# A change to a kernel

A Trainium2 kernel in raw Bass. Each change is traced through the code before it is run; then its result is given, and at the end why.

## The inputs

From the reference program:

~~~python
D_MODEL = 1024
BATCH = 1
SEQ = 1024
DEPTH = 2
DEC_BATCH = 8
DEC_SEQ = 4
PAST_LEN = 2048
PAGE_SIZE = 128
N_EVEN = (DEPTH + 1) // 2
N_ODD = DEPTH // 2
EPS = 1e-6
A_HEAD_DIM = 64
A_HEADS_PER_GROUP = 4
A_GROUPS = ((128, 1), (512, 4), (2048, 16))
A_N_GROUPS = len(A_GROUPS)
A_HEADS = A_N_GROUPS * A_HEADS_PER_GROUP
A_OUT = A_HEADS_PER_GROUP * A_HEAD_DIM
A_QKV = 3 * A_HEADS * A_HEAD_DIM
A_BLOCK = 128
A_SCALE = A_HEAD_DIM ** -0.5
N_BUCKETS = 32
BUCKET_MAX_DIST = 2048
B_HEAD_DIM = 64
B_HEADS = 12
B_WIDTH = B_HEADS * B_HEAD_DIM
DECAY_LORA = 64
AAA_LORA = 64
GATE_LORA = 160
B_COLS = 3 * B_WIDTH + DECAY_LORA + AAA_LORA + GATE_LORA
E_COLS = A_QKV + B_COLS
MIX_WIDTH = A_OUT + B_WIDTH
LNX_EPS = 64e-5
C_EXPAND = 128
C_HEADS = D_MODEL // C_EXPAND
C_FDIM = C_HEADS * C_EXPAND
C_VDIM_HEAD = D_MODEL // C_HEADS
C_COLS = 2 * C_FDIM + 2 * D_MODEL
C_CHUNK = 64
D_FF = 4 * D_MODEL
kernel_name = 'hybrid_dilated_rwkv7_hgrn2_step'
~~~

The reference program's inputs, by name, type and shape:

~~~text
x_prompt: float32 [1, 1024, 1024]
x_sample: float32 [8, 4, 1024]
cache_a0: float32 [1, 8, 128, 2, 4, 64]
cache_a1: float32 [1, 8, 512, 2, 4, 64]
cache_a2: float32 [1, 8, 2048, 2, 4, 64]
state_b_shift: float32 [1, 8, 2592]
state_b_wkv: float32 [1, 8, 12, 64, 64]
state_c: float32 [1, 8, 8, 128, 128]
rel_bias: float32 [32, 12]
norm_mix: float32 [2, 1024]
norm_mlp: float32 [2, 1024]
norm_final: float32 [1024]
e_w_in: float32 [1, 1024, 4896]
e_mu: float32 [1, 2592]
e_w0: float32 [1, 768]
e_w2: float32 [1, 64, 768]
e_a0: float32 [1, 768]
e_a2: float32 [1, 64, 768]
e_g2: float32 [1, 160, 768]
e_k_k: float32 [1, 768]
e_k_a: float32 [1, 768]
e_r_k: float32 [1, 12, 64]
e_lnx_w: float32 [1, 768]
e_lnx_b: float32 [1, 768]
e_w_out: float32 [1, 1024, 1024]
c_w_in: float32 [1, 1024, 4096]
c_lb_raw: float32 [2, 1024]
c_norm: float32 [1, 1024]
c_w_out: float32 [1, 1024, 1024]
mlp_up: float32 [2, 1024, 4096]
mlp_down: float32 [2, 4096, 1024]
~~~

## The kernel

This version passes the check below. Parts that the changes do not touch are left out, as marked.

~~~python
from contextlib import ExitStack, contextmanager
import numpy as np
import concourse.bass as bass
from concourse import mybir
F32 = mybir.dt.float32
F32R = mybir.dt.float32r
BF16 = mybir.dt.bfloat16
U8 = mybir.dt.uint8
ALU = mybir.AluOpType
ACT = mybir.ActivationFunctionType
AX = mybir.AxisListType
P = 128
D = 1024
KC = D // P
SEQ = 1024
NSEQ, DSEQ = 8, 4
NS = NSEQ * DSEQ
T = SEQ + NS
NT = 3
TC = T // NT
# ... lines 21 to 24 left out
        self.sem, self.known, self.count = sem, known, 0
# ... lines 26 to 29 left out
    def step(self, label=None):
        self.count += 1
        if label is not None:
            assert label not in self.inside or self.base is None, label
            if self.base is None:
                self.known[label] = (0, self.count, 0, 1)
            else:
                self.inside.append(label)
                self.known[label] = (self.base, self.count - self.base, self.known.get(label, (0, 0, 1, 1))[2],
                                     self.rounds)
        return 1
    @contextmanager
    def loop(self, engine, rounds, first=0):
# ... lines 43 to 55 left out
        self.steps = {name: Steps(ctx.enter_context(nc.semaphore(f"{name}_done")), known)
                      for name in ("pe", "act", "dve", "pool")}
        self.pe_done, self.act_done, self.dve_done, self.pool_done = (s.sem for s in self.steps.values())
    def value(self, label, i=None, lag=0):
        if label not in self.known:
            return 1
        base, place, per, rounds = self.known[label]
        if per == 0:
            return base + place
        if i is None:
            return base + (rounds - 1 - lag) * per + place
        if isinstance(i, int):
            return base + (i - lag) * per + place
        assert base + place - lag * per > 0 or base == 0, label
        return i * per + (base + place - lag * per)
    def sem(self, label):
        return self.steps[label.split(".")[0]].sem
    def at(self, label, i=None, lag=0):
        return self.sem(label), self.value(label, i, lag)
    def before(self, label, i=None):
# ... lines 76 to 82 left out
W_SLOTS = 3
# ... lines 84 to 88 left out
ARENA = CONST + 9216
# ... lines 90 to 93 left out
HALF, HALF_LOWER, MASKS = 21, 27, 28
VEC = {}
# ... lines 96 to 105 left out
class Kernel:
    def __init__(self, nc, ctx, io, known):
        self.nc, self.ctx, self.io = nc, ctx, io
        self.plan = Plan(nc, ctx, known)
# ... lines 110 to 121 left out
        self.ident = self.at("ident", [P, P], F32, o); o += 512
        self.ones = self.at("ones", [P, P], F32, o); o += 512
        self.half_ones = self.at("half_ones", [P, P], F32, o); o += 512
        self.masks = self.at("masks", [P, MASKS, P], U8, o); o += MASKS * P
        self.masks_in = self.at("masks_in", [P, MASKS, P], F32, ARENA + 57472)
        self.seq_mask = self.at("seq_mask", [2 * NS, NSEQ], F32, o); o += NSEQ * 4
        self.ident2 = self.at("ident2", [P, 64], F32, o); o += 256
        self.last_rows = self.at("last_rows", [P, 9 * 21], F32, o); o += 9 * 21 * 4
        self.one_less_ka = self.at("one_less_ka", [P, 6], F32, o); o += 24
        self.shift = self.at("shift", [P, 8 * 21], F32, o); o += 8 * 21 * 4
        assert o <= ARENA, o - ARENA
        self.x = self.at("x", [P, KC, T], F32, X_AT)
        self.psum = ctx.enter_context(nc.psum_tensor("psum", [P, 8, 512], F32))
# ... lines 135 to 137 left out
    def at(self, name, shape, dtype, offset):
        size = {F32: 4, F32R: 4, BF16: 2, U8: 1}[dtype]
        for n in shape[1:]:
            size *= n
        assert offset % 4 == 0 and offset + size <= 229368, (name, offset + size - 229368)
        return self.nc.alloc_sbuf_tensor_at(name, shape, dtype, offset=offset, align_bytes=4)
    def sem(self, name):
        if name not in self.dma_sems:
            self.dma_sems[name] = self.ctx.enter_context(self.nc.semaphore(name))
        return self.dma_sems[name]
    def column(self, name, c, lo=0, hi=P):
        n = VEC[name][0] + c
        return self.vec[lo:hi, n:n + 1]
    def level(self, n, w=None):
        mask = self.masks[:, HALF + n].rearrange("p (w t) -> p w t", w=2)
# ... lines 153 to 155 left out
    def near(self):
        return self.masks[:, HALF_LOWER, 0:64].unsqueeze(1).broadcast_to([P, 4, 64])
    def known_alias(self, name, label):
        self.plan.known[name] = self.plan.known[label]
        for s in self.plan.steps.values():
            if s.base is not None and label in s.inside:
                s.inside.append(name)
# ... lines 163 to 174 stand in the diff
        hi, lo = (w.rearrange("p k c -> p (k c)") for w in (slots or self.slots)[slot])
        pool.wait_ge(self.sem("w_loaded"), (n + 1) * 16)
        s = plan.steps["pool"]
        pool.tensor_tensor(hi, raw, self.zeros, ALU.add).then_inc(s.sem, s.step())
        pool.wait_ge(s.sem, n * 2 + self.pool_first + 1)
        pool.tensor_tensor(lo, raw, hi.bitcast(F32), ALU.subtract).then_inc(s.sem, s.step())
    def weight_ready(self, pe, n):
        pe.wait_ge(self.plan.steps["pool"].sem, (n + 1) * 2 + self.pool_first)
    def product(self, pe, slot, bank, c, acts=None, ks=range(KC), start=True, stop=True):
        out = self.psum[:, bank, 0:TC]
        cols = slice(c * TC, (c + 1) * TC)
        w_hi, w_lo = self.slots[slot]
        hi, lo = acts or self.acts[0]
        for k in ks:
            for m, (w, h) in enumerate(((w_hi, hi), (w_hi, lo), (w_lo, hi))):
                last = pe.matmul(out, w[:, k, :], h[:, k, cols], start=(start and k == ks[0] and m == 0),
                                 stop=(stop and k == ks[-1] and m == 2))
        return last
class Norm:
    STEPS, LATE = KC * NT, 12
    def __init__(self, K, name, gain, ready, free, act, scratch):
        self.K, self.n, self.gain, self.ready, self.free = K, name, gain, ready, free
        self.hi, self.lo = K.acts[act]
        self.sq = K.at(f"{name}_sq", [P, 4, TC], F32, scratch)
        self.acc = K.at(f"{name}_acc", [P, NT, TC], F32, scratch + 16 * TC)
        self.rstd = K.at(f"{name}_rstd", [P, NT, TC], F32, scratch + 28 * TC)
        self.h = K.at(f"{name}_h", [P, 4, TC], F32, scratch + 40 * TC)
    def cols(self, t):
        c = t // KC
        return slice(c * TC, (c + 1) * TC)
    def act_square(self, act, t):
        K, n, at = self.K, self.n, self.K.plan.at
        s = K.plan.steps["act"]
        c, k = divmod(t, KC)
        act.wait_ge(*self.ready(c, k))
        if t == 0:
            for label in self.free:
                act.wait_ge(*at(label))
        if k == 0:
            dst = self.acc[:, c]
        else:
            dst = self.sq[:, t % 4]
            if t >= 5:
                act.wait_ge(*at(f"dve.{n}.acc{t - 4 if (t - 4) % KC else t - 5}"))
        act.activation(dst, K.x[:, k, self.cols(t)], ACT.Square).then_inc(s.sem, s.step(f"act.{n}.sq{t}"))
    def act_root(self, act, c):
        K, n, at = self.K, self.n, self.K.plan.at
# ... lines 222 to 227 left out
    def act_high(self, act, t):
        K, n, at = self.K, self.n, self.K.plan.at
        s = K.plan.steps["act"]
        act.wait_ge(*at(f"dve.{n}.h{t}"))
        act.activation(self.hi[:, t % KC, self.cols(t)], self.h[:, t % 4], ACT.Copy).then_inc(s.sem, s.step(f"act.{n}.hi{t}"))
# ... lines 233 to 242 left out
    def dve_sum(self, dve, t):
        K, n, at = self.K, self.n, self.K.plan.at
# ... lines 245 to 248 left out
        dve.wait_ge(*at(f"act.{n}.sq{t}"))
        if k > 1:
            dve.wait_ge(*at(f"dve.{n}.acc{t - 1}"))
        dve.tensor_tensor(self.acc[:, c], self.acc[:, c], self.sq[:, t % 4], ALU.add).then_inc(s.sem, s.step(f"dve.{n}.acc{t}"))
    def dve_scale(self, dve, t):
        K, n, at = self.K, self.n, self.K.plan.at
# ... lines 255 to 257 left out
        if t >= 4:
            dve.wait_ge(*at(f"dve.{n}.lo{t - 4}"))
        dve.scalar_tensor_tensor(out=self.h[:, t % 4], in0=K.x[:, k, self.cols(t)], scalar=K.column(self.gain, k),
                                 in1=self.rstd[:, c], op0=ALU.mult, op1=ALU.mult).then_inc(s.sem, s.step(f"dve.{n}.h{t}"))
    def dve_low(self, dve, t):
        K, n, at = self.K, self.n, self.K.plan.at
        s = K.plan.steps["dve"]
        k, cols = t % KC, self.cols(t)
        dve.wait_ge(*at(f"act.{n}.hi{t}"))
        dve.tensor_tensor(self.lo[:, k, cols], self.h[:, t % 4], self.hi[:, k, cols].bitcast(F32), ALU.subtract)\
            .then_inc(s.sem, s.step(f"dve.{n}.lo{t}"))
# ... lines 269 to 277 left out
    def pe_sum(self, pe, c):
        K, n, at = self.K, self.n, self.K.plan.at
        s = K.plan.steps["pe"]
        pe.wait_ge(*at(f"dve.{n}.acc{KC * c + KC - 1}"))
        if c == 2:
            pe.wait_ge(*at(f"act.{n}.ln0"))
        pe.matmul(K.psum[:, 6 + c % 2, 0:TC], K.ones[:, :], self.acc[:, c], start=True, stop=True)\
            .then_inc(s.sem, s.step(f"pe.{n}.sum{c}"))
    def end(self):
        return f"dve.{self.n}.lo{self.STEPS - 1}"
# ... lines 288 to 313 stand in the diff
            if t >= a + 2:
                self.dve_low(dve, t - 2)
        self.dve_low(dve, b - 2)
        self.dve_low(dve, b - 1)
class FinalNorm(Norm):
    def __init__(self, K, name, gain, ready, free, act, scratch):
        super().__init__(K, name, gain, ready, free, act, scratch)
# ... lines 321 to 323 left out
    def dve_late(self, dve, t):
        K, n, at = self.K, self.n, self.K.plan.at
# ... lines 326 to 328 left out
        c, k = divmod(t, KC)
# ... lines 330 to 334 left out
    def store(self, sp):
        K, n = self.K, self.n
        for t in range(0, self.STEPS, 2):
            sp.wait_ge(*K.plan.at(f"dve.{n}.y{t + 1}"))
            sp.dma_start(K.io["y"][:, t % KC:t % KC + 2, self.cols(t)], self.y[:, t % 8:t % 8 + 2])\
                .then_inc(K.sem(f"y_stored{t // 2 % 4}"), 16)
        for b in range(4):
            sp.wait_ge(K.sem(f"y_stored{b}"), 3 * 16)
class Ahead:
    def __init__(self, K, name, gain, out, act):
        self.K, self.n, self.gain, self.out = K, name, gain, out
        self.hi, self.lo = K.acts[act]
        self.rstd = K.at(f"{name}_rstd", [P, NT, TC], F32, LEFT + 2 * W_TILE)
        self.sq = K.at(f"{name}_sq", [P, 2, TC], F32, LEFT + 2 * W_TILE + WIDE)
        self.acc = K.at(f"{name}_acc", [P, NT, TC], F32, LEFT + 2 * W_TILE + WIDE + 8 * TC)
    def act(self, act):
        K, n, at = self.K, self.n, self.K.plan.at
        s = K.plan.steps["act"]
        def square(k, c):
            m = NT * k + c
            if k == 0:
                dst = self.acc[:, c]
            else:
                dst = self.sq[:, m % 2]
                if m >= NT + 2:
                    act.wait_ge(*at(f"dve.{n}.acc{m - 2}"))
            act.activation(dst, K.x[:, k, c * TC:(c + 1) * TC], ACT.Square).then_inc(s.sem, s.step(f"act.{n}.sq{m}"))
# ... lines 362 to 383 left out
    def low(self, dve, k, c=None):
        K, n, at = self.K, self.n, self.K.plan.at
        s = K.plan.steps["dve"]
        cols = slice(0, T) if c is None else slice(c * TC, (c + 1) * TC)
        name = f"{k}" if c is None else f"{k}.{c}"
        dve.wait_ge(*at(f"act.{n}.hi{name}"))
        dve.scalar_tensor_tensor(out=self.lo[:, k, cols], in0=K.x[:, k, cols], scalar=K.column(self.gain, k),
                                 in1=self.hi[:, k, cols].bitcast(F32), op0=ALU.mult, op1=ALU.subtract)\
            .then_inc(s.sem, s.step(f"dve.{n}.lo{name}"))
    def add(self, dve, k):
        K, n, at = self.K, self.n, self.K.plan.at
        s = K.plan.steps["dve"]
        for c in range(NT):
            m = NT * k + c
            dve.wait_ge(*at(f"act.{n}.sq{m}"))
            if k > 1:
                dve.wait_ge(*at(f"dve.{n}.acc{m - NT}"))
# ... lines 401 to 416 left out
    def pe_sum(self, pe):
        K, n, at = self.K, self.n, self.K.plan.at
        s = K.plan.steps["pe"]
        pe.wait_ge(*at(f"dve.{n}.acc{NT * KC - 1}"))
        for c in range(NT):
            if c == 2:
                pe.wait_ge(*at(f"act.{n}.ln0"))
            pe.matmul(K.psum[:, 6 + c % 2, 0:TC], K.ones[:, :], self.acc[:, c], start=True, stop=True)\
                .then_inc(s.sem, s.step(f"pe.{n}.sum{c}"))
    def wait_chunk(self, pe, c):
        at = self.K.plan.at
        pe.wait_ge(*at(f"dve.{self.n}.lo{KC - 2}"))
        pe.wait_ge(*at(f"dve.{self.n}.lo{KC - 1}.{c}"))
class MLP:
    GROUPS, RING, CHUNKS = FF_TILES // 2, 6, 30
    def __init__(self, K, name, w0, norm, after, act):
        self.K, self.n, self.w0, self.norm, self.after = K, name, w0, norm, after
        self.hi, self.lo = K.acts[act]
# ... lines 435 to 492 left out
        K, n, plan = self.K, self.n, self.K.plan
# ... lines 494 to 539 left out
    def act(self, act):
        K, n, plan = self.K, self.n, self.K.plan
        s = plan.steps["act"]
        def do(section, p, what, g, i, chunk):
# ... lines 544 to 561 left out
            for m in range(2 * NT):
# ... lines 563 to 565 left out
                if m >= 2:
                    act.wait_ge(plan.dve_done, plan.value(f"dve.{here}.lo{(m - 2) // NT}.{(m - 2) % NT}", i))
# ... lines 568 to 572 left out
    def dve(self, dve):
        K, n, plan = self.K, self.n, self.K.plan
        s = plan.steps["dve"]
        def do(section, p, what, g, i, chunk):
            here = f"{n}.{section}{p}"
            if what == "up":
                def low(m):
# ... lines 580 to 583 left out
                    dve.tensor_tensor(self.u_lo[:, 2 * g + j, cols], self.u[:, m % 2],
                                      self.u_hi[:, 2 * g + j, cols].bitcast(F32), ALU.subtract)\
                        .then_inc(s.sem, s.step(f"dve.{here}.lo{j}.{c}"))
                for m in range(2 * NT):
# ... lines 588 to 590 left out
                    if section == "head" and j == 0:
                        dve.wait_ge(*plan.at(f"act.{self.norm.n}.rms{c}"))
# ... lines 593 to 619 left out
    def ready(self, c, k):
        return self.K.plan.at(f"dve.{self.n}.tail2.add{k}.{c}")
# ... lines 622 to 640 left out
        K = self.K
# ... lines 642 to 650 left out
class Setup:
    def act(self, act, K):
        io, plan = K.io, K.plan
# ... lines 654 to 663 stand in the diff
        act.wait_ge(plan.dve_done, plan.value("dve.setup.shift"))
        act.activation(K.derived[:, 32:48], K.derived[:, 32:48], ACT.Exp).then_inc(s.sem, s.step("act.setup.exp"))
    def dve(self, dve, K):
        plan = K.plan
        s = plan.steps["dve"]
        d = K.derived
        dve.memset(K.ones[:, :], 1.0).then_inc(s.sem, s.step())
        dve.memset(d[:, 0:1], EPS).then_inc(s.sem, s.step())
        dve.memset(d[:, 1:2], 0.0).then_inc(s.sem, s.step("dve.setup.zero"))
        dve.wait_ge(K.sem("vec_loaded"), 16)
    def dve_masks(self, dve, K):
        plan = K.plan
        s = plan.steps["dve"]
        d = K.derived
        dve.wait_ge(K.sem("constants_loaded"), 6 * 16)
        dve.tensor_copy(K.masks[:], K.masks_in[:]).then_inc(s.sem, s.step("dve.setup.masks"))
        lo, hi = (K.vec[:, VEC[n][0]:VEC[n][0] + KC] for n in ("lb0", "lb1"))
        dve.tensor_tensor(d[:, 48:56], lo, hi, ALU.max).then_inc(s.sem, s.step("dve.setup.max"))
        dve.wait_ge(plan.dve_done, plan.value("dve.setup.max"))
        dve.tensor_tensor(d[:, 32:40], lo, d[:, 48:56], ALU.subtract).then_inc(s.sem, s.step())
        dve.tensor_tensor(d[:, 40:48], hi, d[:, 48:56], ALU.subtract).then_inc(s.sem, s.step("dve.setup.shift"))
        dve.wait_ge(plan.act_done, plan.value("act.setup.exp"))
        dve.tensor_tensor(d[:, 48:56], d[:, 32:40], d[:, 40:48], ALU.add).then_inc(s.sem, s.step("dve.setup.sum"))
        dve.wait_ge(plan.dve_done, plan.value("dve.setup.sum"))
        dve.reciprocal(d[:, 56:64], d[:, 48:56]).then_inc(s.sem, s.step("dve.setup.rec"))
        dve.wait_ge(plan.dve_done, plan.value("dve.setup.rec"))
        dve.tensor_tensor(d[:, 8:16], d[:, 40:48], d[:, 56:64], ALU.mult).then_inc(s.sem, s.step("dve.setup.lb"))
        dve.wait_ge(plan.dve_done, plan.value("dve.setup.lb"))
        dve.tensor_scalar(d[:, 16:24], d[:, 8:16], -1.0, 1.0, ALU.mult, ALU.add)\
            .then_inc(s.sem, s.step("dve.setup.end"))
HEADS_A, HD, WINDOW = 4, 64, 128
DILATION = (1, 4, 16)
# ... lines 696 to 698 left out
REL = 3 * P - 1
def unit(ap, u):
    return ap[:, u * P:(u + 1) * P]
class MixA:
    def __init__(self, K, w0, norm, low_rank):
        self.K, self.w0, self.norm, self.low_rank = K, w0, norm, low_rank
# ... lines 705 to 716 left out
        self.rel = put("rel", 76160, [4, 3, REL])
# ... lines 718 to 722 left out
    def bank(self, g, j):
        return j % 6 if g == 0 else j % 3
# ... lines 725 to 734 left out
    def bias_pe(self, pe):
        K, plan = self.K, self.K.plan
# ... lines 737 to 740 left out
        last.then_inc(plan.steps["pe"].sem, plan.steps["pe"].step("pe.A.rel"))
    def bias_dve(self, dve):
        K, plan = self.K, self.K.plan
        dve.wait_ge(plan.pe_done, plan.value("pe.A.rel"))
        dve.wait_ge(K.sem("rel_loaded"), 48)
        for g in range(3):
            dve.tensor_tensor(self.rel[:, g], self.rel[:, g], K.psum[0:4, 3 + g, 0:REL], ALU.add)\
                .then_inc(plan.steps["dve"].sem, plan.steps["dve"].step(f"dve.A.rel{g}"))
    def bias_act(self, act):
        K, plan = self.K, self.K.plan
        loaded = K.sem("rel_loaded")
# ... lines 752 to 759 stand in the diff
                      bass.AP(rel.tensor, rel.offset, [[0, P], [4 * REL, 3], [1, 4 * REL]])).then_inc(K.sem("rel_stored"), 16)
    def bias_load(self, act, g):
        K = self.K
        rows = K.io["bias_rows"]
        src = bass.AP(rows.tensor, rows.offset + g * P * 4 * REL + P - 1,
                      [[4 * REL - 1, P], [REL, HEADS_A], [1, 2 * P]])
        act.dma_start(self.bias[:], src).then_inc(K.sem("bias_loaded"), 16)
    def project(self, pe, g, j):
        K, plan = self.K, self.K.plan
# ... lines 769 to 778 stand in the diff
        elif g:
# ... lines 780 to 786 stand in the diff
        n, c = self.order(g)[j]
        if g == 2 and j == 0:
            act.wait_ge(K.sem("kv_stored0"), 64)
        act.wait_ge(plan.pe_done, plan.value(f"pe.A{g}.in{n}.{c}"))
        qkv = self.qkv[g % 2]
        r, prompt, bank = DILATION[g], min(SEQ - c * TC, TC), self.bank(g, j)
        dst = qkv[:, n, 0:SEQ].rearrange("p (c i) -> p i c", c=r)[:, c * TC // r:(c * TC + prompt) // r]
        ins = act.activation(dst, ps[:, bank, 0:prompt].rearrange("p (i c) -> p i c", c=r), ACT.Copy)
        if prompt < TC:
            ins = act.activation(qkv[:, n, SEQ:T], ps[:, bank, prompt:TC], ACT.Copy)
# ... lines 797 to 799 left out
            act.dma_start(K.io["kv"][g, n - 2], qkv[:, n]).then_inc(K.sem(f"kv_stored{g}"), 16)
    def pe(self, pe, samples):
        K, plan, ps = self.K, self.K.plan, self.K.psum
# ... lines 803 to 810 stand in the diff
                nonlocal count
                for _ in range(next(places)):
                    if g < 2:
# ... lines 814 to 817 left out
            for u in range(0, NB, 2):
# ... lines 819 to 824 left out
                for k in range(2):
                    for n in range(2):
                        last = pe.transpose(ps[:, b, (2 * k + n) * P:(2 * k + n + 1) * P],
                                            unit(qkv[:, 4 + n], u + k), K.ident[:, :])
# ... lines 829 to 891 left out
        for b in range(NB):
            pe.wait_ge(plan.dve_done, plan.value(f"dve.A.out{b // 4}"))
            bank = 3 + b % 4
# ... lines 895 to 901 left out
    def act(self, act, samples):
        K, plan, ps = self.K, self.K.plan, self.K.psum
# ... lines 904 to 909 left out
        for g in range(3):
# ... lines 911 to 924 left out
            for kind in range(3):
                act.wait_ge(plan.pe_done, plan.value(f"pe.A{g}.row{kind}"))
                dst, size = (self.kv_rows[:, kind - 1, g], NS) if kind else (self.q_rows[:, g], 2 * NS)
# ... lines 928 to 998 left out
    def dve(self, dve, samples):
        K, plan, ps = self.K, self.K.plan, self.K.psum
        s = plan.steps["dve"]
        for g in range(3):
            og = self.og[g]
            dve.wait_ge(K.sem("bias_loaded"), 16 * (g + 1))
            if g == 2:
                dve.memset(self.bias[64:P, :, P:P + 64], FAR).then_inc(s.sem, s.step("dve.A2.cut"))
                dve.wait_ge(plan.dve_done, plan.value("dve.A2.cut"))
            for u in range(NB):
                x = slice(P * self.halves(g, u)[0], 2 * P)
                dve.wait_ge(plan.pe_done, plan.value(f"pe.A{g}.s{u}"))
                if u >= 2:
                    dve.wait_ge(plan.pe_done, plan.value(f"pe.A{g}.pT{u - 2}"))
                elif g:
                    dve.wait_ge(plan.pe_done, plan.value(f"pe.A{g - 1}.pT{NB - 2 + u}"))
                for n in range(2):
                    dve.scalar_tensor_tensor(
                 out=self.s[:, u % 2, n::2, x],
                 in0=ps[:, 3 + n, :].rearrange("p (h x) -> p h x", h=2)[:, :, x], scalar=SCALE,
                 in1=self.bias[:, n::2, x], op0=ALU.mult, op1=ALU.add).then_inc(s.sem, s.step(f"dve.A{g}.s{u}.{n}"))
                dve.wait_ge(plan.dve_done, plan.value(f"dve.A{g}.s{u}.1"))
                dve.tensor_reduce(og[:, u, 260:264], self.s[:, u % 2, :, x], AX.X, ALU.max, negate=True)\
                    .then_inc(s.sem, s.step(f"dve.A{g}.max{u}"))
                if (g, u) == (2, 1):
                    samples.dve_query(dve)
                if g == 2 and u >= 3:
                    self.dve_near(dve, u - 3)
        samples.dve_scores(dve, 0)
        samples.dve_scores(dve, 1)
        self.dve_merge(dve)
# ... lines 1030 to 1042 left out
        K, plan, s = self.K, self.K.plan, self.K.plan.steps["dve"]
# ... lines 1044 to 1074 left out
        K, plan, s = self.K, self.K.plan, self.K.plan.steps["dve"]
# ... lines 1076 to 1097 left out
        K = self.K
# ... lines 1099 to 1102 left out
class SampleA:
# ... lines 1104 to 1106 left out
        self.K, self.rwkv = K, rwkv
# ... lines 1108 to 1138 left out
        io = self.K.io
        cut = slice(256 * part, 256 * part + 256)
# ... lines 1141 to 1149 left out
        for at, count, src in self.source(q, part):
            engine.dma_start(self.cache[slot][:, at:at + count], src).then_inc(self.K.sem(f"cache_loaded{slot}"), 16)
    def act_query(self, act):
        K = self.K
# ... lines 1154 to 1158 left out
        K, plan = self.K, self.K.plan
# ... lines 1160 to 1164 left out
    def act_new(self, act):
        K = self.K
        rows, rel = K.io["rows"], K.io["bias_rows"]
# ... lines 1168 to 1171 left out
        for kind, dst in ((1, self.kn), (2, self.vn)):
# ... lines 1173 to 1186 left out
        for kind, dst in ((0, self.kn), (1, self.vn)):
# ... lines 1188 to 1191 left out
        K, plan, ps = self.K, self.K.plan, self.K.psum
# ... lines 1193 to 1229 left out
        K, plan = self.K, self.K.plan
# ... lines 1231 to 1233 left out
        K, plan, ps = self.K, self.K.plan, self.K.psum
# ... lines 1235 to 1255 left out
    def dve(self, dve):
        K, plan, ps = self.K, self.K.plan, self.K.psum
# ... lines 1258 to 1290 left out
        for q in reversed(range(NSEQ)):
            dst = self.p[:, :, :, 2 * q * (q + 3):2 * q * (q + 3) + HEADS_A]
            src = ps[:, 4, 0:3 * P].rearrange("p (g t h) -> p g t h", g=3, h=HEADS_A)[:, :, DSEQ * q:DSEQ * q + DSEQ]
# ... lines 1294 to 1306 left out
        K, plan, ps = self.K, self.K.plan, self.K.psum
# ... lines 1308 to 1315 left out
        K, plan, ps = self.K, self.K.plan, self.K.psum
# ... lines 1317 to 1333 left out
        K, plan, ps = self.K, self.K.plan, self.K.psum
# ... lines 1335 to 1362 left out
        plan, ps = self.K.plan, self.K.psum
        s = plan.steps["pe"]
        for n, after in ((1, "on"), (0, "o")):
# ... lines 1366 to 1370 left out
class MixB:
# ... lines 1372 to 1376 left out
        self.K, self.w0 = K, w0
# ... lines 1378 to 1409 left out
        self.last = take("last", [P, NSEQ])
# ... lines 1411 to 1423 left out
        self.A = K.at("b_A", [P, 2, 4, P], F32, e_at + 3 * WIDE)
# ... lines 1425 to 1464 left out
        K, s = self.K, self.K.plan.steps["pe"]
# ... lines 1466 to 1469 left out
    def evacuate(self, act, i, n, c):
        K, ps, at = self.K, self.K.psum, self.K.plan.at
# ... lines 1472 to 1485 left out
        src = ps[:, self.unit_bank(i, n, c), 0:TC]
# ... lines 1487 to 1509 left out
        K, plan, ps = self.K, self.K.plan, self.K.psum
        s = plan.steps["pe"]
        B = self.banks
        at = plan.at
# ... lines 1514 to 1638 left out
        K, plan, ps, B = self.K, self.K.plan, self.K.psum, self.banks
        s, at, raw = plan.steps["pe"], self.K.plan.at, self.raw[i % 2]
        for x, src, after in (("a", self.e[0], "aT"), ("b", raw[0], "bT"), ("k", self.e[1], "kT"), ("v", self.rkv[2], "x2s")):
# ... lines 1642 to 1647 left out
        plan, ps, B = self.K.plan, self.K.psum, self.banks
        s, raw = plan.steps["pe"], self.raw[i % 2]
        aT, bT = self.e[0], raw[0]
        last = {}
# ... lines 1652 to 1673 left out
        plan, ps, B = self.K.plan, self.K.psum, self.banks
# ... lines 1675 to 1678 left out
        last = {}
# ... lines 1680 to 1687 left out
        plan, ps, B = self.K.plan, self.K.psum, self.banks
        s, at, raw = plan.steps["pe"], self.K.plan.at, self.raw[i % 2]
# ... lines 1690 to 1693 left out
        last = {}
# ... lines 1695 to 1702 left out
        plan, ps, B = self.K.plan, self.K.psum, self.banks
        s, at = plan.steps["pe"], self.K.plan.at
# ... lines 1705 to 1713 left out
        plan, ps, B = self.K.plan, self.K.psum, self.banks
        s, at = plan.steps["pe"], self.K.plan.at
# ... lines 1716 to 1725 left out
        plan, ps, B = self.K.plan, self.K.psum, self.banks
# ... lines 1727 to 1775 left out
    def pe_MN(self, pe, i, G):
# ... lines 1777 to 1779 left out
        bank = B.of(f"{i}.MN{G}")
# ... lines 1781 to 1878 left out
    def pe_sample_GW(self, pe, i):
# ... lines 1880 to 1884 left out
        bank = B.of(f"{i}.sGW")
# ... lines 1886 to 1931 left out
    def act(self, act, out):
# ... lines 1933 to 1936 left out
        def load_x(k):
            act.dma_start(K.x[:, k], K.io["x_in"][:, k]).then_inc(K.sem("x_loaded"), 16)
# ... lines 1939 to 2321 left out
    def dve_near(self, dve, i, G):
# ... lines 2323 to 2335 left out
        for e in range(2):
            bank = ps[:, B.of(f"{i}.LN{G}e{e}"), :]
# ... lines 2338 to 2340 left out
    def dve_score(self, dve, i, G, name, mask):
        K, plan, ps, B = self.K, self.K.plan, self.K.psum, self.banks
        s, at = plan.steps["dve"], self.K.plan.at
        dst = {"KA": self.KA, "RB": self.RB, "RK": self.RK}[name]
# ... lines 2345 to 2363 left out
    def dve_MN(self, dve, i, G):
        K, plan, ps, B = self.K, self.K.plan, self.K.psum, self.banks
        s, at = plan.steps["dve"], self.K.plan.at
        bank = ps[:, B.of(f"{i}.MN{G}"), :].rearrange("p (w j x) -> p w j x", w=2, j=4)
# ... lines 2368 to 2387 left out
    def dve_sample_scores(self, dve, i):
# ... lines 2389 to 2395 left out
        for e in range(2):
            bank = ps[0:NS, B.of(f"{i}.ssce{e}"), 0:5 * NS].rearrange("p (n t) -> p n t", n=5)
# ... lines 2398 to 2425 left out
class LowRank:
# ... lines 2427 to 2436 left out
    def evacuate(self, act, j):
# ... lines 2438 to 2444 left out
        src = ps[:, j % 2, 0:TC]
# ... lines 2446 to 2454 left out
    def act(self, act):
        K, plan, m = self.K, self.K.plan, self.m
        s = plan.steps["act"]
        act.wait_ge(plan.dve_done, plan.value("dve.low.x2"))
        act.activation(m.low[0:64], m.low[0:64], ACT.Tanh).then_inc(s.sem, s.step("act.low.tanh"))
        act.activation(m.g_hi[:], m.g_hi[:], ACT.Sigmoid).then_inc(s.sem, s.step("act.low.sig1"))
        act.activation(m.g_lo[:], m.g_lo[:], ACT.Sigmoid).then_inc(s.sem, s.step("act.low.end"))
    def dve(self, dve):
        K, plan, m = self.K, self.K.plan, self.m
        s = plan.steps["dve"]
        for n in range(3):
            dve.memset(m.raw[1][n][:, 0:1], 0.0).then_inc(s.sem, s.step())
            pads = m.raw[1][n][:, 1 + SEQ:].rearrange("p (q w) -> p q w", w=DSEQ + 1)[:, :, 0]
            dve.tensor_copy(pads, K.shift[:, 8 * (18 + n):8 * (19 + n)]).then_inc(s.sem, s.step())
        dve.memset(m.reset[:], 1.0).then_inc(s.sem, s.step("dve.low.ones"))
        dve.wait_ge(plan.dve_done, plan.value("dve.low.ones"))
        dve.memset(m.reset[:, 0:SEQ].rearrange("p (b t) -> p b t", t=P)[:, :, 0], 0.0).then_inc(s.sem, s.step())
        dve.memset(m.reset[:, SEQ:T].rearrange("p (q w) -> p q w", w=DSEQ)[:, :, 0], 0.0).then_inc(s.sem, s.step())
        o, ka = VEC["k_a"][0], VEC["k_a"][1]
        dve.tensor_scalar(K.one_less_ka[:, :], K.vec[:, o:o + ka], -1.0, 1.0, ALU.mult, ALU.add)\
            .then_inc(s.sem, s.step("dve.low.zero"))
        dve.wait_ge(plan.dve_done, plan.value("dve.low.zero"))
        for n in range(3):
            raw, x = m.raw[1][n], (m.low, m.g_hi, m.g_lo)[n]
            dve.wait_ge(plan.act_done, plan.value(f"act.low.in{n}.{NT - 1}"))
            mid = raw[:, 1 + SEQ:].rearrange("p (q w) -> p q w", w=DSEQ + 1)
            xs = x[:, SEQ:T].rearrange("p (q w) -> p q w", w=DSEQ)
            at = 9 * (18 + n)
            dve.tensor_copy(K.last_rows[:, at:at + 1], raw[:, SEQ:SEQ + 1]).then_inc(s.sem, s.step())
            dve.tensor_copy(K.last_rows[:, at + 1:at + 9], mid[:, :, DSEQ]).then_inc(s.sem, s.step())
            dve.tensor_tensor(x[:, 0:SEQ], raw[:, 0:SEQ], raw[:, 1:1 + SEQ], ALU.subtract).then_inc(s.sem, s.step())
            dve.tensor_tensor(xs, mid[:, :, 0:DSEQ], mid[:, :, 1:], ALU.subtract)\
                .then_inc(s.sem, s.step(f"dve.low.d{n}"))
            dve.wait_ge(plan.dve_done, plan.value(f"dve.low.d{n}"))
            mu = K.column("mu", 18 + n)
            dve.scalar_tensor_tensor(out=x[:, 0:SEQ], in0=x[:, 0:SEQ], scalar=mu, in1=raw[:, 1:1 + SEQ],
                                     op0=ALU.mult, op1=ALU.add).then_inc(s.sem, s.step())
            dve.scalar_tensor_tensor(out=xs, in0=xs, scalar=mu, in1=mid[:, :, 1:], op0=ALU.mult, op1=ALU.add)\
                .then_inc(s.sem, s.step(f"dve.low.x{n}"))
# ... lines 2494 to 2510 left out
class MixC:
    HEADS, READ = KC, 16
# ... lines 2513 to 2675 left out
    def act(self, act, out):
# ... lines 2677 to 2683 left out
        def evacuate(h, m):
# ... lines 2685 to 2687 left out
            dst = (self.q, self.sig, self.i, self.gates[h % 2])[n]
# ... lines 2689 to 2760 left out
    def dve(self, dve, out):
# ... lines 2762 to 2827 left out
        def gated(h):
            dve.wait_ge(*at(f"act.C.{h}.sq"))
            dst = self.o if h < self.HEADS - 1 else self.q
# ... lines 2831 to 2882 left out
class Project:
# ... lines 2884 to 2895 left out
    def act(self, act):
        K, n, at = self.K, self.n, self.K.plan.at
        s = K.plan.steps["act"]
        src, label = self.last
        for c in range(NT):
            cols = slice(c * TC, (c + 1) * TC)
            act.wait_ge(*at(label(c)))
            act.activation(self.hi[:, KC - 1, cols], src[:, cols], ACT.Copy).then_inc(s.sem, s.step(f"act.{n}.hi{c}"))
        if self.scaled:
            act.preload_act_table_set("natural_log_exp_and_others")
            for c in range(NT):
                cols = slice(c * TC, (c + 1) * TC)
                act.wait_ge(*at(f"pe.{n}.sum{c}"))
                act.activation(self.rstd[:, cols], K.psum[:, self.banks[3 + c][0], 0:TC], ACT.Ln, bias=K.derived[:, 0:1],
                               scale=1.0 / D).then_inc(s.sem, s.step(f"act.{n}.ln{c}"))
                act.wait_ge(*at(f"act.{n}.ln{c}"))
                act.activation(self.rstd[:, cols], self.rstd[:, cols], ACT.Exp, scale=-0.5)\
                    .then_inc(s.sem, s.step(f"act.{n}.rms{c}"))
    def dve_low(self, dve):
        K, n, at = self.K, self.n, self.K.plan.at
        s = K.plan.steps["dve"]
        src, label = self.last
# ... lines 2918 to 2922 left out
    def dve(self, dve, norm, x_ready=()):
        K, n, at = self.K, self.n, self.K.plan.at
        s = K.plan.steps["dve"]
        for sem, value in x_ready:
            dve.wait_ge(sem, value)
        for k in range(KC):
            for c in range(NT):
                cols = slice(c * TC, (c + 1) * TC)
                x, out = K.x[:, k, cols], K.psum[:, self.banks[(NT * k + c) % len(self.banks)][0], 0:TC]
                dve.wait_ge(*at(f"pe.{n}.out{k}.{c}"))
                if self.scaled:
                    if k == 0:
                        dve.wait_ge(*at(f"act.{n}.rms{c}"))
                    else:
                        dve.wait_ge(*at(f"dve.{n}.add{k - 1}.{c}"))
                    dve.tensor_tensor(self.tmp[:, cols], out, self.rstd[:, cols], ALU.mult)\
                        .then_inc(s.sem, s.step(f"dve.{n}.out{k}.{c}"))
                    dve.wait_ge(*at(f"dve.{n}.out{k}.{c}"))
                    out = self.tmp[:, cols]
                dve.tensor_tensor(x, x, out, ALU.add).then_inc(s.sem, s.step(f"dve.{n}.add{k}.{c}"))
                norm.dve_step(dve, k, c)
    def begin(self, pe, m):
# ... lines 2945 to 2950 left out
        bank, label = self.banks[m % len(self.banks)]
# ... lines 2952 to 2956 left out
    def complete(self, pe, m):
# ... lines 2958 to 2960 left out
        if k == 0:
            pe.wait_ge(*at(f"dve.{n}.lo{c}"))
        K.product(pe, k % 2, self.banks[m % len(self.banks)][0], c, (self.hi, self.lo), range(KC - 1, KC), start=False)\
            .then_inc(s.sem, s.step(f"pe.{n}.out{k}.{c}"))
    def pe_sum(self, pe):
        K, n, at = self.K, self.n, self.K.plan.at
        s = K.plan.steps["pe"]
        acc, label = self.acc
        for c in range(NT):
            bank, free = self.banks[3 + c]
            pe.wait_ge(*at(label))
            pe.wait_ge(*at(free))
            pe.matmul(K.psum[:, bank, 0:TC], K.ones[:, :], acc[:, c * TC:(c + 1) * TC], start=True, stop=True)\
                .then_inc(s.sem, s.step(f"pe.{n}.sum{c}"))
            self.banks[3 + c] = (bank, f"act.{n}.ln{c}")
# ... lines 2976 to 2981 left out
    def pool(self, pool, before):
        K, n = self.K, self.n
        split, zeros = K.sem(f"{n}_split"), K.derived[:, 1:2].broadcast_to([P, T])
        for k in range(KC):
            pool.wait_ge(*K.plan.at(f"pe.{n}.out{k - 2}.{NT - 1}" if k >= 2 else before[k]))
            K.split_weight(pool, self.w0 + k, k % 2)
            if k == 1:
                for j in range(KC - 1):
# ... lines 2990 to 2993 left out
                    pool.tensor_tensor(self.lo[:, j], raw, self.hi[:, j].bitcast(F32), ALU.subtract).then_inc(split, 1)
# ... lines 2995 to 3005 left out
def program(nc, io, known):
    with ExitStack() as ctx:
        K = Kernel(nc, ctx, io, known)
        setup = Setup()
        norm_mix0 = FirstNorm(K, "nm0", "norm_mix0", lambda c, k: (K.sem(f"x_in{c}"), 16), [], 0, ARENA + 37632)
# ... lines 3011 to 3013 left out
        attention = MixA(K, 0, norm_mix0, low_rank)
        sample_attention = SampleA(K, attention, rwkv)
# ... lines 3016 to 3019 left out
        norm_mix1 = Norm(K, "nm1", "norm_mix1", lambda c, k: mlp0.ready(c, k), ["pe.ff0.tail0.up1.2"], 1, ACT_HI + 8 * WIDE)
# ... lines 3021 to 3024 left out
        out1 = Project(K, "out1", w0, "c_o", 1, hgrn.tail_banks(), (hgrn.q, lambda c: f"dve.C.{KC - 1}.gated"),
                       (hgrn.acc, f"dve.C.{KC - 1}.acc"))
        norm_mlp1 = Ahead(K, "nf1", "norm_mlp1", "out1", 0)
        w0 += TILES_OUT
        final = FinalNorm(K, "end", "norm_final", lambda c, k: mlp1.ready(c, k), ["pe.ff1.tail0.up1.2"], 0, ACT_HI)
        mlp1 = MLP(K, "ff1", w0, norm_mlp1, final, 0)
        w0 += TILES_MLP
        tiles = w0
# ... lines 3033 to 3039 stand in the diff
        @block.gpsimd
        def _(pool):
            K.plan.steps["pool"].begin(pool)
            pool.wait_ge(K.plan.dve_done, K.plan.value("dve.setup.zero"))
            attention.pool(pool)
# ... lines 3045 to 3050 left out
            mlp1.pool(pool, [f"pe.out1.out{KC - 2 + j}.{NT - 1}" for j in range(2)])
        @block.scalar
        def _(act):
# ... lines 3054 to 3060 stand in the diff
            low_rank.act(act)
            sample_attention.act_end(act)
# ... lines 3063 to 3071 left out
            act.wait_ge(K.sem("b_prompt_state_stored"), rwkv.PAIRS * 16)
            act.wait_ge(K.sem("b_state_stored"), rwkv.PAIRS * 16)
        @block.vector
# ... lines 3075 to 3082 stand in the diff
            low_rank.dve(dve)
            sample_attention.dve_end(dve)
            rwkv.dve(dve)
# ... lines 3086 to 3088 left out
            hgrn.dve(dve, out1)
            out1.dve(dve, norm_mlp1)
            mlp1.dve(dve)
# ... lines 3092 to 3099 stand in the diff
            rwkv.pe(pe, out0)
            out0.pe(pe)
            mlp0.pe(pe)
# ... lines 3103 to 3105 left out
            final.pe_sum(pe, 2)
def build(nc, known):
    io = {name: nc.dram_tensor(name, shape, dtype, kind="ExternalInput").ap() for name, shape, dtype in INPUTS}
    for name, shape in OUTPUTS:
        io[name] = nc.dram_tensor(name, shape, F32, kind="ExternalOutput").ap()
    for name, shape in SCRATCH:
        io[name] = nc.dram_tensor(name, shape, F32, kind="Internal").ap()
# ... lines 3113 to 3135 left out
def constants():
    f = np.float32
    s, t = np.arange(P)[:, None], np.arange(P)[None]
    masks = np.zeros((P, MASKS, P), f)
# ... lines 3140 to 3160 left out
def lay_out(a):
# ... lines 3162 to 3174 left out
    shift = repeated(a["state_b_shift"][0]).reshape(NSEQ, 21, P).transpose(2, 1, 0).reshape(P, -1)
# ... lines 3176 to 3212 left out
~~~

## The check

Each version is built for the chip and then run in the instruction-level simulator with its race detector on. The run must end, and the outputs must be finite and agree with the reference within bounds. A version can fail by a data race, a semaphore race, a deadlock, NaN or inf, wrong values, a read of memory that it has not written, or a refusal by the build. The simulator fills memory that was never written with NaN and refuses most reads of bytes that still belong to an earlier tile.

## Change 1, to the kernel above

~~~diff
--- before.py
+++ after.py
@@ -163,12 +163,11 @@
     def load_weight(self, sp, n, i=None):
         if not isinstance(n, int) or n > 0:
             sp.wait_ge(self.plan.steps["pool"].sem, n * 2 + self.pool_first)
-        if isinstance(n, int) and n == 0:
-            for c in range(NT):
-                cols = slice(c * TC, (c + 1) * TC)
-                sp.dma_start(self.x[:, :, cols], self.io["x_in"][:, :, cols]).then_inc(self.sem(f"x_in{c}"), 16)
         sp.dma_start(self.w_raw[:, :], self.io["weights"][bass.ds(n, 1)].rearrange("o p w -> (o p) w"))\
             .then_inc(self.sem("w_loaded"), 16)
+    def load_x(self, sp, c):
+        cols = slice(c * TC, (c + 1) * TC)
+        sp.dma_start(self.x[:, :, cols], self.io["x_in"][:, :, cols]).then_inc(self.sem(f"x_in{c}"), 16)
     def split_weight(self, pool, n, slot, slots=None):
         plan = self.plan
         raw = self.w_raw[:, :]
@@ -288,26 +287,52 @@
     def wait_chunk(self, pe, c):
         pe.wait_ge(*self.K.plan.at(f"dve.{self.n}.lo{KC * (c + 1) - 1}"))
 class FirstNorm(Norm):
-    def act(self, act):
+    def first(self, k):
+        return self.sq[:, k] if k < 4 else self.acc[:, 0] if k == 4 else self.h[:, k - 5]
+    def act_first(self, act):
+        K, n = self.K, self.n
+        s = K.plan.steps["act"]
         act.preload_act_table_set("natural_log_exp_and_others")
-        for t in range(12):
-            self.act_square(act, t)
+        act.wait_ge(*self.ready(0, 0))
+        for k in range(KC):
+            act.activation(self.first(k), K.x[:, k, 0:TC], ACT.Square).then_inc(s.sem, s.step(f"act.{n}.sq{k}"))
         self.act_root(act, 0)
-        for t in range(8):
+        for t in range(4):
             self.act_high(act, t)
-        for t in range(12, 24):
-            self.act_square(act, t)
+        for t in range(4, 8):
+            self.act_high(act, t)
+            self.act_square(act, 2 * t)
+            self.act_square(act, 2 * t + 1)
+    def act_rest(self, act):
         self.act_root(act, 1)
+        for t in range(8, 12):
+            self.act_high(act, t)
+        for t in range(12, 16):
+            self.act_high(act, t)
+            self.act_square(act, 2 * t - 8)
+            self.act_square(act, 2 * t - 7)
         self.act_root(act, 2)
-        for t in range(8, 24):
+        for t in range(16, 24):
             self.act_high(act, t)
-    def dve(self, dve):
-        for t in range(12):
+    def pe_first(self, pe):
+        K, n, at = self.K, self.n, self.K.plan.at
+        s = K.plan.steps["pe"]
+        pe.wait_ge(*at("dve.setup.zero"))
+        for k in range(KC):
+            pe.wait_ge(*at(f"act.{n}.sq{k}"))
+            last = pe.matmul(K.psum[:, 6, 0:TC], K.ones[:, :], self.first(k), start=(k == 0), stop=(k == KC - 1))
+        last.then_inc(s.sem, s.step(f"pe.{n}.sum0"))
+    def wait_row(self, pe, t):
+        pe.wait_ge(*self.K.plan.at(f"dve.{self.n}.lo{t}"))
+    def dve_first(self, dve):
+        self.dve_part(dve, 0, 8)
+    def dve_rest(self, dve):
+        for t in range(8, 16):
             self.dve_sum(dve, t)
-        self.dve_part(dve, 0, 8)
-        for t in range(12, 24):
+        self.dve_part(dve, 8, 16)
+        for t in range(16, 24):
             self.dve_sum(dve, t)
-        self.dve_part(dve, 8, 24)
+        self.dve_part(dve, 16, 24)
     def dve_part(self, dve, a, b):
         for t in range(a, b):
             self.dve_scale(dve, t)
@@ -654,10 +679,11 @@
         s = plan.steps["act"]
         loaded = K.sem("constants_loaded")
         act.dma_start(K.vec[:], io["vec"]).then_inc(K.sem("vec_loaded"), 16)
-        for dst, src in ((K.ident, "ident"), (K.half_ones, "half_ones"), (K.masks_in, "masks"),
-                         (K.seq_mask, "seq_mask"), (K.ident2, "ident2"),
-                         (K.shift, "shift_in")):
+        for dst, src in ((K.ident, "ident"), (K.half_ones, "half_ones"), (K.seq_mask, "seq_mask"),
+                         (K.ident2, "ident2"), (K.shift, "shift_in")):
             act.dma_start(dst[:], io[src]).then_inc(loaded, 16)
+    def act_masks(self, act, K):
+        act.dma_start(K.masks_in[:], K.io["masks"]).then_inc(K.sem("constants_loaded"), 16)
     def act_exp(self, act, K):
         plan = K.plan
         s = plan.steps["act"]
@@ -752,8 +778,12 @@
         act.dma_start(self.rel_in[:], K.io["rel_bias"]).then_inc(loaded, 16)
         act.dma_start(self.onehot[:], K.io["onehot"]).then_inc(loaded, 16)
         act.dma_start(self.rel[:], K.io["outside"]).then_inc(loaded, 16)
+    def bias_store(self, act):
+        K, plan = self.K, self.K.plan
         act.wait_ge(plan.dve_done, plan.value("dve.A.rel2"))
         act.dma_start(K.io["rel_rows"].rearrange("g h m -> h g m"), self.rel[:]).then_inc(K.sem("rel_stored"), 16)
+    def bias_spread(self, act):
+        K = self.K
         act.wait_ge(K.sem("rel_stored"), 16)
         rel, rows = K.io["rel_rows"], K.io["bias_rows"]
         act.dma_start(bass.AP(rows.tensor, rows.offset, [[4 * REL, P], [P * 4 * REL, 3], [1, 4 * REL]]),
@@ -769,10 +799,10 @@
         s = plan.steps["pe"]
         n, c = self.order(g)[j]
         w = 6 * g + n
-        if g == 0 and n == 0:
-            self.norm.wait_chunk(pe, c)
         if c == 0:
             K.weight_ready(pe, self.w0 + w)
+        if g == 0 and 3 <= j < 6:
+            pe.wait_ge(plan.dve_done, plan.value(f"dve.A.rel{j - 3}"))
         if g == 0 and j >= 6:
             nn, cc = self.order(0)[j - 6]
             pe.wait_ge(plan.act_done, plan.value(f"act.A0.in{nn}.{cc}"))
@@ -780,7 +810,13 @@
             gg, jj = (g, j - 3) if j >= 3 else (g - 1, (12 if g == 1 else 15) + j)
             nn, cc = self.order(gg)[jj]
             pe.wait_ge(plan.act_done, plan.value(f"act.A{gg}.in{nn}.{cc}"))
-        K.product(pe, w % W_SLOTS, self.bank(g, j), c).then_inc(s.sem, s.step(f"pe.A{g}.in{n}.{c}"))
+        if g == 0 and n == 0:
+            for k in range(KC):
+                self.norm.wait_row(pe, KC * c + k)
+                last = K.product(pe, w % W_SLOTS, self.bank(g, j), c, ks=range(k, k + 1), start=(k == 0), stop=(k == KC - 1))
+        else:
+            last = K.product(pe, w % W_SLOTS, self.bank(g, j), c)
+        last.then_inc(s.sem, s.step(f"pe.A{g}.in{n}.{c}"))
     def evacuate(self, act, g, j):
         K, plan, ps = self.K, self.K.plan, self.K.psum
         s = plan.steps["act"]
@@ -803,8 +839,8 @@
         s = plan.steps["pe"]
         for j in range(18):
             self.project(pe, 0, j)
-            if j < 2:
-                self.norm.pe_sum(pe, 1 + j)
+            if j in (1, 4):
+                self.norm.pe_sum(pe, 1 + j // 3)
         for g in range(3):
             qkv, count, places = self.qkv[g % 2], 0, iter(self.places(g))
             def ahead():
@@ -3033,7 +3069,10 @@
         block = ctx.enter_context(nc.Block())
         @block.sync
         def _(sp):
+            K.load_x(sp, 0)
             K.load_weight(sp, 0)
+            for c in range(1, NT):
+                K.load_x(sp, c)
             with sp.Fori(1, tiles) as n:
                 K.load_weight(sp, n)
             final.store(sp)
@@ -3054,7 +3093,11 @@
             K.plan.steps["act"].begin(act)
             setup.act(act, K)
             attention.bias_act(act)
-            norm_mix0.act(act)
+            norm_mix0.act_first(act)
+            setup.act_masks(act, K)
+            attention.bias_store(act)
+            norm_mix0.act_rest(act)
+            attention.bias_spread(act)
             setup.act_exp(act, K)
             attention.act(act, sample_attention)
             sample_attention.act(act)
@@ -3075,8 +3118,9 @@
         def _(dve):
             K.plan.steps["dve"].begin(dve)
             setup.dve(dve, K)
+            norm_mix0.dve_first(dve)
             attention.bias_dve(dve)
-            norm_mix0.dve(dve)
+            norm_mix0.dve_rest(dve)
             setup.dve_masks(dve, K)
             attention.dve(dve, sample_attention)
             sample_attention.dve(dve)
@@ -3092,8 +3136,8 @@
         @block.tensor
         def _(pe):
             K.plan.steps["pe"].begin(pe)
+            norm_mix0.pe_first(pe)
             attention.bias_pe(pe)
-            norm_mix0.pe_sum(pe, 0)
             attention.pe(pe, sample_attention)
             sample_attention.pe(pe)
             sample_attention.pe_end(pe)
~~~

### Trace

1. The hunks, in order.
- `load_weight` loses the three x loads; a new `load_x(sp, c)` carries one, on semaphore `x_in{c}`.
- `FirstNorm` is rebuilt. Chunk 0 squares go to `first(k)` (`sq[0..3]`, `acc[:, 0]`, `h[0..2]`) and the PE sums them in bank 6. ACT and DVE work is split into first and rest parts.
- `Setup.act`: the masks load moves to `act_masks`, still on `constants_loaded`.
- `bias_act` is split into loads, `bias_store` and `bias_spread`.
- `project`: a row-wise wait and product for g = 0, n = 0, plus waits on `dve.A.rel{j - 3}` for j = 3..5.
- `MixA.pe`: `pe_sum(1)` and `pe_sum(2)` move to j = 1 and j = 4.
- Block bodies: sync, scalar, vector and tensor are reordered to match.

2. Loads. Sync now issues x chunk 0, weight 0, then x chunks 1 and 2. `x_in0` gets one 16. ACT's `act.wait_ge(*self.ready(0, 0))` takes `x_in0` at 16, and later squares wait for `x_in1` and `x_in2` through `act_square`. Each semaphore has one DMA, so a wait of 16 means the chunk has landed. This closes.

3. Chunk 0 squares and their reader. `act_first` writes `first(0..3)` = `sq[:, 0..3]`, `first(4)` = `acc[:, 0]`, and `first(5..7)` = `h[:, 0..2]`, each with the step `act.nm0.sq{k}`. `pe_first` waits for `dve.setup.zero`, which comes after the `ones` memset on DVE, then for each `sq{k}`, and accumulates eight matmuls into `psum[:, 6, 0:TC]`. TC is 1056 / 3 = 352, within the 512 fp32 columns of a bank. Start is set only at k = 0, which the Trainium skill's PSUM page requires of a group's first matmul. The last matmul carries `pe.nm0.sum0`. These bytes are written before they are read.

4. Can `h[:, 0..2]` be overwritten by `dve_scale` while the PE still reads it? `dve_scale(0)` reads `rstd[:, 0]`, which comes from `act_root(0)` after `sum0`; its own wait is in the left-out lines 255 to 257. Left open there, as the printed lines do not show it.

5. Waits on labels that no longer exist. `act_square(t)` for k > 0 waits for `dve.{n}.acc{t - 4 if (t - 4) % KC else t - 5}`. Squares 9, 10, 11 and 12 give acc5, acc6, acc7 and (12 - 4 = 8, divisible, so t - 5) acc7. No `dve_sum(t)` below 8 runs now. `value` returns 1 for a label not in `known`, so these become `dve_done >= 1`, met by the first increment of `dve_done`. Are the slots free? Slots `sq[1..3]` and `sq[0]` last held chunk 0 squares, whose reader is the PE; `act_root(0)` consumes that sum earlier on the same queue, although its wait is unprinted. So these four block nothing.

6. Square 13 by hand. t = 13 has c = 1, k = 5, so it goes to `sq[:, 1]` and t >= 5 holds. t - 4 = 9 and 9 % 8 = 1, so the wait is `dve.nm0.acc9`. This label does exist: `dve_sum(dve, 9)` runs in `dve_rest`, whose first loop is `for t in range(8, 16)`. Its value is therefore a DVE count placed after everything in `dve_first` and `bias_dve`.

7. Where does square 13 sit on ACT? The loop is `for t in range(4, 8)`: `act_high(t)`, `act_square(2 * t)`, `act_square(2 * t + 1)`.
- t = 4: hi4, sq8, sq9.
- t = 5: hi5, sq10, sq11.
- t = 6: hi6, sq12, sq13.
- t = 7: hi7, sq14, sq15.
So hi7 is issued only after the wait for acc9 has been passed.

8. What must DVE do before acc9? The vector block runs `setup.dve`, `norm_mix0.dve_first`, `attention.bias_dve`, `norm_mix0.dve_rest`. `dve_first` is `dve_part(dve, 0, 8)`: h0, h1, h2, lo0, h3, lo1, and so on to h7, lo5, then `dve_low(dve, b - 2)` and `dve_low(dve, b - 1)`, which are lo6 and lo7. `dve_low(7)` begins with `dve.wait_ge(*at(f"act.{n}.hi{t}"))`, which is `act.nm0.hi7`.

9. Does this close a cycle? ACT stands at square 13 until `dve.nm0.acc9`. DVE stands at lo7 until `act.nm0.hi7`. hi7 follows square 13 on ACT, and acc9 follows lo7 on DVE. Each engine runs its own stream in order; the skill calls the ScalarE and VectorE queues strict FIFO. No other engine increments `dve_done` or `act_done`, since both come from the engines' own steps. `FirstNorm` as printed does not override `act_square`, `dve_sum` or `dve_low`, so nothing alters those waits.

10. Was the same wait harmless before? The old order issued hi0 to hi7 before square 12, and DVE's lo0 to lo7 needed nothing later from ACT. Square 13 then waited for acc9, which the old DVE emitted in its first loop over 0..11, ahead of `dve_part`. Both sides of that order are gone.

11. The same pattern in `act_rest`: t = 12..15 issue squares 16 to 23. Square 21 asks for acc17, which `dve_rest` emits after `dve_part(8, 16)`, whose lo15 needs hi15. At t = 14 ACT issues hi14, sq20, sq21, and hi15 follows only at t = 15. A second cycle of the same shape stands there, though never reached.

12. Remaining places. `pe_sum(1)` at j = 1 needs acc15, also behind the stall. The new waits on `dve.A.rel0..2` protect banks 3 to 5, which `bias_dve` reads, before project j = 3..5 write them. The masks load still reaches `constants_loaded` as the sixth DMA of 6 * 16. `bias_store` waits for `dve.A.rel2`, which lies behind `dve_first` as well, and `bias_spread` keeps its wait on `rel_stored`.

13. Weighing. The cycle of steps 6 to 9 holds on every schedule, because it consists only of program order on two queues and two waits with real counts. No output is stored before it, and the possible hazard of step 4 is only unprinted. The forecast is a hang early in the first norm: ACT at square 13, DVE at lo7, with the PE and the rest waiting behind them.

Verdict before the run: it deadlocks (chance of passing: 3 in 100).

### Result

The version deadlocked.

~~~text
DeadlockException: Deadlock detected!
simulate(): machine quiescent with 43 timeline(s) still parked — deadlock:
  core 0 I-1171: parked on SemWait { wait: SyncWait { sync_type: semaphore, id: 103, ant_name: Some("dve_done"), wait_mode: sem_ge_imm, wait_value: Some(279), wait_reg: None }, receive_overhead_ns: 8 }
  core 0 I-282: parked on SemWait { wait: SyncWait { sync_type: semaphore, id: 101, ant_name: Some("pe_done"), wait_mode: sem_ge_imm, wait_value: Some(267), wait_reg: None }, receive_overhead_ns: 8 }
  core 0 I-28534: parked on SemWait { wait: SyncWait { sync_type: semaphore, id: 104, ant_name: Some("pool_done"), wait_mode: sem_ge_reg, wait_value: None, wait_reg: Some("SP_tmp_227") }, receive_overhead_ns: 0 }
  core 0 I-4382: parked on SemWait { wait: SyncWait { sync_type: semaphore, id: 102, ant_name: Some("act_done"), wait_mode: sem_ge_imm, wait_value: Some(280), wait_reg: None }, receive_overhead_ns: 7 }
  core 0 I-9344: parked on SemWait { wait: SyncWait { sync_type: semaphore, id: 103, ant_name: Some("dve_done"), wait_mode: sem_ge_imm, wait_value: Some(275), wait_reg: None }, receive_overhead_ns: 29 }
[cut]
~~~

## Trying a fix

Steps 6 to 9 found it, and step 11 its twin. Counting from 256, a likely start, `dve_done` 279 is acc9, `act_done` 280 is hi7 and `dve_done` 275 is lo7. The list is cut. Each loop must issue its last `act_high` before square 13 or 21.

~~~diff
--- before.py
+++ after.py
@@ -302,6 +302,7 @@
         for t in range(4, 8):
             self.act_high(act, t)
-            self.act_square(act, 2 * t)
-            self.act_square(act, 2 * t + 1)
+            self.act_square(act, t + 4)
+        for t in range(12, 16):
+            self.act_square(act, t)
     def act_rest(self, act):
         self.act_root(act, 1)
@@ -310,6 +311,7 @@
         for t in range(12, 16):
             self.act_high(act, t)
-            self.act_square(act, 2 * t - 8)
-            self.act_square(act, 2 * t - 7)
+            self.act_square(act, t + 4)
+        for t in range(20, 24):
+            self.act_square(act, t)
         self.act_root(act, 2)
         for t in range(16, 24):
~~~

hi7 now precedes square 13 and hi15 precedes square 21, so lo7 and lo15 complete and the sums can follow. Squares 8 to 11 and 16 to 19 remain interleaved and need no later sum. Step totals and slot waits stay the same. The main risk is the unprinted `order`: `project` j = 1 must not need chunk 1 before `pe_sum(1)`. The likely reading of `pe_done` 267 as the eleventh PE step fits a safe order, so passing is likely. Chance of passing: 88 in 100.

The patched version passed the check.

The pass confirms that the two loops can finish with squares 13 and 21 behind hi7 and hi15; neither hunk was tested alone, and the patched version was not run on a chip. It cures the fault, giving up the interleaving of squares 12 to 15 and 20 to 23 with `act_high`. "Each loop must issue" is too strong: acc9 and acc17 could move ahead on DVE. The offset and `order` were guesses at left-out lines.

## Why change 1 failed

The deciding rule comes from the code's two program orders, with the strict FIFO queues that the Trainium skill gives ScalarE and VectorE: a wait must not depend, through another engine, on a later instruction of its own queue. Before change 1, all of hi0 to hi7 preceded square 12, and acc9 preceded `dve_part`. A chip would hang too (not run).

The trace in hindsight. The verdict before the run was right, and steps 6 to 9 decided it.

Step 11's second cycle is real in the code, though the stall came first, so the failing version never met it. The patched version has not got it, because squares 20 to 23 follow hi15.

Step 4 rested on left-out lines 255 to 257, and step 5 on an unprinted wait in `act_root`. The patched version keeps both arrangements, and its pass with the race detector on removes those doubts in the simulator only.

To carry over. When work of several engines is interleaved anew, write out their program orders and check that no wait depends, through one or more other engines, on a later instruction of its own queue; here square 13 needed acc9, which needed hi7.
